# A change to a kernel

A Trainium2 kernel in raw Bass. Each change is traced through the code before it is run; then its result is given, and at the end why.

## The inputs

From the reference program:

~~~python
D_MODEL = 1024
BATCH = 1
SEQ = 256
DEPTH = 2
CHUNK = 64
D_MIX = D_MODEL
D_SSM = D_MIX // 2
SSM_GROUP_DIM = 16
SSM_GROUPS = D_SSM // SSM_GROUP_DIM
SSM_STATE = 64
D_ATTN = D_MIX - D_SSM
HEAD_DIM = 64
N_HEADS = D_ATTN // HEAD_DIM
N_KV_HEADS = 2
GQA_GROUP = N_HEADS // N_KV_HEADS
WINDOW = 128
WINDOW_CHUNKS = WINDOW // CHUNK
D_IN = D_SSM + D_ATTN + 2 * N_KV_HEADS * HEAD_DIM
D_FF = 2816
N_EXPERTS = 8
TOP_K = 2
D_FF_EXPERT = 3584
MOE_BLOCK = 128
N_DENSE = (DEPTH + 1) // 2
N_MOE = DEPTH // 2
RMS_EPS = 1e-6
NEG_INF = -1e30
kernel_name = "hybrid_s5_swa_sink_moe_adaln_trunk"
~~~

The reference program's inputs, by name, type and shape:

~~~text
x: float32 [1, 256, 1024]
c: float32 [1, 1024]
norm_mix_g: float32 [2, 1024]
norm_ffn_g: float32 [2, 1024]
w_ada: float32 [2, 1024, 6144]
b_ada: float32 [2, 6144]
w_in: float32 [2, 1024, 1280]
ssm_lam_re: float32 [2, 32, 64]
ssm_lam_im: float32 [2, 32, 64]
ssm_b_re: float32 [2, 32, 64, 16]
ssm_b_im: float32 [2, 32, 64, 16]
ssm_c_re: float32 [2, 32, 16, 64]
ssm_c_im: float32 [2, 32, 16, 64]
ssm_d: float32 [2, 512]
ssm_log_step: float32 [2, 32]
ssm_w_glu: float32 [2, 512, 512]
attn_sinks: float32 [2, 8]
out_norm_ssm_g: float32 [2, 512]
out_norm_attn_g: float32 [2, 512]
w_out: float32 [2, 1024, 1024]
ffn_w_gate: float32 [1, 1024, 2816]
ffn_w_up: float32 [1, 1024, 2816]
ffn_w_down: float32 [1, 2816, 1024]
moe_w_router: float32 [1, 1024, 8]
moe_w_gate: float32 [1, 8, 1024, 3584]
moe_w_up: float32 [1, 8, 1024, 3584]
moe_w_down: float32 [1, 8, 3584, 1024]
final_norm_g: float32 [1024]
~~~

## The kernel

This version passes the check below. Parts that the changes do not touch are left out, as marked.

~~~python
import math
from contextlib import ExitStack
import concourse.bass as bass
from concourse import mybir
F32 = mybir.dt.float32
F32R = mybir.dt.float32r
I32 = mybir.dt.int32
ALU = mybir.AluOpType
ACT = mybir.ActivationFunctionType
AX = mybir.AxisListType.X
P = 128
D = 1024
KC = D // P
T = 256
TT = T // P
DEPTH = 2
D_SSM, GROUP, STATE = 512, 16, 64
UT = D_SSM // P
PAIRS = (D_SSM // GROUP) * STATE // P
GT = P // GROUP
HD, HEADS, KVH = 64, 8, 2
HPK = HEADS // KVH
CH = 64
NCH = T // CH
D_FF = 2816
FT = D_FF // P
E, F_E = 8, 3584
FE_T = F_E // P
FG = F_E // 512
# ... lines 30 to 37 left out
SLOTS = 7
UNIT = 1024
SPLITS = 4
PER_JOB = 4 * FG + FE_T // 2
UPJ = 2 * PER_JOB
# ... lines 43 to 55 left out
SH_M, SC_M, G_M, SH_F, SC_F, G_F = range(6)
def build(nc, x, small, prm, bc, cst, w_ada, b_ada, w_in, w_glu, w_out, w_gate, w_up, w_down,
          moe_gate, moe_up, moe_down, final_g, out):
    with ExitStack() as ctx:
        sem = lambda name: ctx.enter_context(nc.semaphore(name))
        at = [(nc.sbuf_base + 63) // 64 * 64]
        def place(name, shape, dt=F32, offset=None):
            size = 4
            for n in shape[1:]:
                size *= n
            if offset is None:
                offset = at[0]
                at[0] += (size + 63) // 64 * 64
            return nc.alloc_sbuf_tensor_at(name, shape, dt, offset=offset)
# ... lines 70 to 73 left out
        ring = place("ring", [P, SLOTS, 2048])
        r_split = region(4 * 8192)
        r_tab = region(32768)
        r_blk = region(32768)
        xs = place("xs", [P, TT, D])
        xn = place("xn", [P, TT, D])
        r_hT = region(8192)
# ... lines 81 to 104 left out
        yT = place("yT", [P, 2 * UT, T], offset=r_split)
        uT = place("uT", [P, UT, T], offset=r_split + 8192)
        sig = place("sig", [P, UT, T], offset=r_split + 8192)
        qT = place("qT", [P, HPK, T], offset=r_split + 12288)
        kz = place("kz", [P, KVH, T], offset=r_split + 16384)
        vt = place("vt", [P, 3, P], offset=r_split + 18432)
# ... lines 111 to 117 stand in the diff
        cos_t = place("cos_t", [P, PAIRS, T], offset=r_tab)
        sin_t = place("sin_t", [P, PAIRS, T], offset=r_tab + 16384)
        b_re = place("b_re", [P, PAIRS, P], offset=r_blk)
        b_im = place("b_im", [P, PAIRS, P], offset=r_blk + 8192)
        c_re = place("c_re", [P, PAIRS, P], offset=r_blk + 16384)
        c_im = place("c_im", [P, PAIRS, P], offset=r_blk + 24576)
        z = xn[:, :, :].rearrange("p t (c n) -> p (t c) n", n=512)
        z_re = [z[:, 2 * b, :].rearrange("p (q n) -> p q n", q=2) for b in range(2)]
        z_im = [z[:, 2 * b + 1, :].rearrange("p (q n) -> p q n", q=2) for b in range(2)]
        sc = xn[:, :, :].rearrange("p t (h n) -> p t h n", h=HEADS)
# ... lines 128 to 133 stand in the diff
        w_lo = [place(f"w_lo{i}", [P, UNIT], F32R, offset=r_split + 8192 * i + 4096) for i in range(SPLITS)]
        e_act = place("e_act", [P, F_E], offset=r_tab)
        eT_hi = place("eT_hi", [P, FE_T, P], F32R, offset=r_tab + 14336)
        eT_lo = place("eT_lo", [P, FE_T, P], F32R, offset=r_tab + 28672)
        hg = place("hg", [P, KC, P], offset=r_tab + 43008)
        hg_hi = place("hg_hi", [P, KC, P], F32R, offset=r_tab + 47104)
        hg_lo = place("hg_lo", [P, KC, P], F32R, offset=r_tab + 51200)
# ... lines 141 to 164 left out
        ps = ctx.enter_context(nc.psum_tensor("ps", [P, 8, 512], F32))
# ... lines 166 to 177 left out
        mask_ch = const("mask_ch")
# ... lines 179 to 181 left out
        loaded = [sem(f"slot{i}_loaded") for i in range(SLOTS)]
        c_in, params_in, const_in, x_in, bc_in, gbias_in, fg_in, stored = (
            sem(n) for n in ("c_in", "params_in", "const_in", "x_in", "bc_in", "gbias_in", "fg_in", "stored"))
        c_silu, c_spread = sem("c_silu"), sem("c_spread")
        mod_psum, mod_taken, mod_summed, mod_mix, mod_ffn = (
            sem(n) for n in ("mod_psum", "mod_taken", "mod_summed", "mod_mix", "mod_ffn"))
        x_updated, squares, variance, deviation, normed = (
            sem(n) for n in ("x_updated", "squares", "variance", "deviation", "normed"))
        turned, hT_dve, hT_act = sem("turned"), sem("hT_dve"), sem("hT_act")
# ... lines 191 to 198 stand in the diff
        kz_zero = sem("kz_zero")
# ... lines 200 to 207 stand in the diff
        e_silu, e_prod, e_turned, eT_high, eT_ready = (
            sem(n) for n in ("e_silu", "e_prod", "e_turned", "eT_high", "eT_ready"))
        sel_made, sel_turned, selT_ready, gathered, hg_mod, hg_high, hg_ready = (
            sem(n) for n in ("sel_made", "sel_turned", "selT_ready", "gathered", "hg_mod", "hg_high", "hg_ready"))
        zeroed, y_out, scattered, last_scattered, added = (
            sem(n) for n in ("zeroed", "y_out", "scattered", "last_scattered", "added"))
        dve_step, dve_job, act_step, pool_step = (
            sem(n) for n in ("dve_step", "dve_job", "act_step", "pool_step"))
        def chain(eng, s):
            done = [0]
            def link(ins):
                done[0] += 1
                ins.then_inc(s, 1)
                eng.wait_ge(s, done[0])
            return link
        stream = []
        def cols(w, k0, kn, c0, cn):
            return w.rearrange("(k p) n -> p k n", p=P)[:, k0:k0 + kn, c0:c0 + cn]
# ... lines 226 to 229 left out
        def stream_mod(l, cg):
            for half in range(2):
                if (l, cg) in ON_DVE and (half == 0 or of_dve(l, cg) == KC):
                    used = (mod_summed, ON_DVE.index((l, cg)) + 1)
                else:
                    used = (mod_psum, MODS.index((l, cg)) + 1)
                stream.append((cols(w_ada[l], 4 * half, 4, 512 * cg, 512), (4, 512), used))
            at_mod[l, cg] = len(stream) - 2
        UNITS = [("u", 0), ("u", 1), ("u", 2), ("u", 3), ("q", 0), ("q", 1), ("q", 2), ("q", 3),
                 ("v", 0), ("k", 0), ("v", 1), ("v", 2)]
        def in_chunk(kind, which):
            c = {"u": 0, "q": 4, "k": 8, "v": 9}[kind] + (0 if kind == "v" else which)
# ... lines 242 to 249 stand in the diff
                for cg in range(4):
                    stream_mod(0, cg)
            for i in range(5):
                at_in[l, i] = len(stream)
                last = max(n for n, (kind, which) in enumerate(UNITS) if in_chunk(kind, which)[0] == i)
                stream.append((cols(w_in[l], 0, KC, 256 * i, 256), (KC, 256), (projected, 12 * l + last + 1)))
# ... lines 256 to 264 left out
            if l == 0:
                for g in range(GG):
                    at_gu[g] = len(stream)
                    for i, w in enumerate((w_gate, w_up)):
                        stream.append((cols(w[0], 0, KC, 256 * g, 256), (KC, 256), (e_low, 4 * g + 2 * i + 2)))
                    if g in GU_MODS:
# ... lines 271 to 287 stand in the diff
        block = ctx.enter_context(nc.Block())
        @block.sync
        def _(sp):
            sp.dma_start(smalls[:], small).then_inc(c_in, 16)
            def load(n):
                src, shape, _ = stream[n]
# ... lines 294 to 296 left out
                sp.dma_start(slot(n, shape), src).then_inc(loaded[n % SLOTS], 16)
# ... lines 298 to 301 left out
            def load_job(job, expert, first=False):
                def expert_cols(w, k0, kn, c0, cn):
                    return w[bass.ds(expert, 1)].rearrange("a (k p) n -> p (a k) n", p=P)[:, k0:k0 + kn, c0:c0 + cn]
                for k in range(PER_JOB):
                    if k < 4 * FG:
                        w = (moe_gate, moe_up)[k // 2 % 2][0]
                        src, shape = expert_cols(w, 4 * (k % 2), 4, 512 * (k // 4), 512), (4, 512)
                    else:
                        src, shape = expert_cols(moe_down[0], 2 * (k - 4 * FG), 2, 0, D), (2, D)
                    if first and k < SLOTS:
                        sp.wait_ge(*stream[base + k - SLOTS][2])
                    else:
                        sp.wait_ge(e_low, U0 + UPJ * job + 2 * (k - SLOTS + 1))
                    sp.dma_start(slot(base + k, shape), src).then_inc(loaded[(base + k) % SLOTS], 16)
# ... lines 316 to 350 left out
                    link(ins)
            return ins
        @block.gpsimd
        def _(pool):
# ... lines 355 to 361 stand in the diff
            def make_matrices(l):
# ... lines 363 to 378 stand in the diff
                link(nc.gpsimd.tensor_tensor(t1, cim, ki, ALU.mult))
# ... lines 380 to 387 stand in the diff
                            o, v[:, 4 * u:4 * u + 4, :].unsqueeze(2).to_broadcast([P, 4, GT, GROUP]),
                            mask_st.unsqueeze(3).to_broadcast([P, 4, GT, GROUP]), ALU.mult)
                ins.then_inc(matrices, 1)
            def turn_back(l, j):
                pool.wait_ge(scanned, 8 * l + j + 1)
                if 8 * l + j >= 2:
                    pool.wait_ge(y_psum, 8 * l + j - 1)
                if j == 0:
                    pool.wait_ge(matrices, l + 1)
# ... lines 397 to 407 left out
                nc.gpsimd.tensor_tensor(im, im, st_t[j % 2][:], ALU.add).then_inc(rotated, 1)
# ... lines 409 to 415 left out
            pool.wait_ge(matrices, 1)
# ... lines 417 to 422 left out
            load_gate(gate_m, b_ada[1, G_M * D:(G_M + 1) * D], gbias_in)
            pool.wait_ge(bu_used, 8)
            pool.wait_ge(out_psum, 5)
            pool.wait_ge(mod_psum, 9)
            pool.wait_ge(gbias_in, 48)
            load_gate(gate_f1, b_ada[1, G_F * D:(G_F + 1) * D], gbias_in)
# ... lines 429 to 436 stand in the diff
            load_gate(gate_m, final_g, fg_in)
        @block.scalar
        def _(act):
            link = chain(act, act_step)
# ... lines 441 to 446 left out
                    A(xn[:, t, :], xs[:, t, :], ACT.Square, accum_out=sq_sum[:, t:t + 1]).then_inc(squares, 1)
                    act.wait_ge(variance, 2 * n + t + 1)
                    A(rstd[:, t:t + 1], rstd[:, t:t + 1], ACT.Sqrt).then_inc(deviation, 1)
            def modulate(n):
# ... lines 451 to 456 stand in the diff
            act.dma_start(prms[:], prm).then_inc(params_in, 16)
            act.dma_start(k_st[:], cst).then_inc(const_in, 16)
            act.wait_ge(c_in, 16)
# ... lines 460 to 468 left out
            for l in range(DEPTH):
# ... lines 470 to 475 left out
                for n, (kind, which) in enumerate(UNITS):
                    act.wait_ge(projected, 12 * l + n + 1)
                    if kind == "u":
                        nc.scalar.copy(uT[:, which, :], ps[:, 7, 0:T]).then_inc(proj_out, 1)
                    elif kind == "q":
                        nc.scalar.mul(qT[:, which, :], ps[:, 7, 0:T], HD ** -0.5).then_inc(proj_out, 1)
                    elif kind == "k":
                        act.wait_ge(kz_zero, l + 1)
                        link(nc.scalar.copy(kz[0:HD, 0, :], ps[0:HD, 7, 0:T]))
                        nc.scalar.copy(kz[HD:P, 1, :], ps[HD:P, 7, 0:T]).then_inc(proj_out, 1)
                    else:
                        nc.scalar.copy(vt[:, which, :], ps[:, 7, 0:P]).then_inc(proj_out, 1)
# ... lines 488 to 508 left out
                if l == 0:
                    def high(g, i):
                        src = chunk(act, at_gu[g] + i // 2)
                        act.wait_ge(e_free, 4 * g + i + 1)
                        nc.scalar.copy(w_hi[i][:], src[:, 4 * (i % 2):4 * (i % 2) + 4, :]).then_inc(e_high, 1)
# ... lines 514 to 516 left out
                if l == 0:
                    for half, done in ((0, hT_dve), (1, hT_act)):
                        act.wait_ge(done, 8)
                        nc.scalar.copy(hT_hi[:, 4 * half:4 * half + 4, :],
                                       hT[:, 4 * half:4 * half + 4, :]).then_inc(hT_high, 1)
                    def silu(g):
                        act.wait_ge(e_free, SPLITS + 4 * (g + 1))
                        if g:
                            act.wait_ge(gu_out, g)
                        A(sil[:], ps[:, 2 + 2 * (g % 2), :], ACT.Silu).then_inc(gu_silu, 1)
                    for g in range(GG):
                        for i in range(4):
                            if g or i >= 2:
                                high(g, i)
# ... lines 531 to 536 stand in the diff
            more = act.value_load(over[0:1, 0:1], min_val=0, max_val=1)
            def gathered_high(job):
                for h in range(2):
                    act.wait_ge(hg_mod, 2 * job + h + 1)
                    nc.scalar.copy(hg_hi[:, 4 * h:4 * h + 4, :], hg[:, 4 * h:4 * h + 4, :]).then_inc(hg_high, 1)
            def products_out(job):
                act.wait_ge(e_free, U0 + UPJ * job + SPLITS)
                act.wait_ge(scattered, 2 * job)
                for h in range(2):
                    nc.scalar.copy(y_sb[:, 512 * h:512 * h + 512], ps[:, 6 + h, :]).then_inc(y_out, 1)
            def act_job(job, first=False):
                for k in range(PER_JOB):
                    n = base + k
# ... lines 550 to 556 stand in the diff
                            gathered_high(0)
                            act.wait_ge(zeroed, 1)
                        products_out(job)
                    if k == 6:
                        act.wait_ge(sel_turned, job + 1)
                        nc.scalar.copy(selT[:].rearrange("p t n -> p (t n)"), ps[:, 4, 0:T]).then_inc(selT_ready, 1)
                    g = (k - 5) // 4
                    if (k - 5) % 4 == 0 and 0 <= g < FG:
                        act.wait_ge(e_free, U0 + UPJ * job + SPLITS + 2 * (4 * g + 4))
# ... lines 566 to 585 left out
        def _(dve):
# ... lines 587 to 589 left out
            def norm_tile(n, t):
                one = slice(t, t + 1)
                dve.wait_ge(squares, 2 * n + t + 1)
                TS(rstd[:, one], sq_sum[:, one], 1.0 / D, EPS, ALU.mult, ALU.add).then_inc(variance, 1)
# ... lines 594 to 603 left out
            def take(l, cg):
                m = MODS.index((l, cg))
                dve.wait_ge(mod_psum, m + 1)
                bank = ps[:, mod_bank(m), :]
                if cg // 2 in (G_M, G_F):
                    dve.wait_ge(gbias_in, 32 if l == 0 else 64)
                    dst = (gate_m if cg // 2 == G_M else (gate_f, gate_f1)[l])[:, 512 * (cg % 2):512 * (cg % 2) + 512]
                    ins = TTo(dst, dst, bank, ALU.add)
                else:
                    if m:
                        dve.wait_ge(mod_taken, m)
                    if (l, cg) in ON_DVE:
                        ins = V.tensor_copy(mod_raw[:, 4 * cg:4 * cg + 4], bank[:, 0:4])
                    for i in () if (l, cg) in ON_DVE else range(4):
                        ins = V.tensor_tensor_reduce(mod_diag[:, i, :], bank[:, P * i:P * i + P], ident, 1.0, 0.0,
                                                     ALU.mult, ALU.add, mod_raw[:, 4 * cg + i:4 * cg + i + 1])
                ins.then_inc(mod_taken, 1)
            def sum_mod(l, cg, ks):
                d = ON_DVE.index((l, cg))
                part = mod_acc[:, d % 3, :]
                for k in ks:
                    w = chunk(dve, at_mod[l, cg] + k // 4)[:, k % 4, :]
                    if k == 0:
                        if d >= 3:
                            dve.wait_ge(mod_psum, MODS.index(ON_DVE[d - 3]) + 1)
                        link(TS(part, w, c_act[:, 0:1], None, ALU.mult))
                    elif k < of_dve(l, cg) - 1:
                        link(STT(part, w, c_act[:, k:k + 1], part, ALU.mult, ALU.add))
                    else:
                        STT(part, w, c_act[:, k:k + 1], part, ALU.mult, ALU.add).then_inc(mod_summed, 1)
            def finish_mod(l, which):
                dve.wait_ge(mod_taken, 12 * l + (4 if which == 0 else 10))
                b = par(l, "b_ada").rearrange("p (m k) -> p m k", k=KC)
                raw = mod_raw[:].rearrange("p (m k) -> p m k", k=KC)
                shift, scale = (SH_M, SC_M) if which == 0 else (SH_F, SC_F)
                link(TTo(mod_s[:, which, :], raw[:, shift, :], b[:, shift, :], ALU.add))
                link(STT(mod_a[:, which, :], raw[:, scale, :], 1.0, b[:, scale, :], ALU.add, ALU.add))
                TTo(mod_a[:, which, :], mod_a[:, which, :], par(l, ("g_mix", "g_ffn")[which]),
                    ALU.mult).then_inc((mod_mix, mod_ffn)[which], 1)
                dve.wait_ge((mod_mix, mod_ffn)[which], l + 1)
# ... lines 644 to 649 stand in the diff
            def state_scalars():
                a, b = PRM["lam_re"]
                lre = prms[:, :, a:b]
                a, b = PRM["lam_im"]
                lim = prms[:, :, a:b]
                t1, t2, t3 = sv["t1"][:], sv["t2"][:], sv["t3"][:]
# ... lines 656 to 688 left out
            V.tensor_copy(c_wide[:], c_act[:].unsqueeze(2).to_broadcast([P, KC, P])).then_inc(c_spread, 1)
# ... lines 690 to 694 left out
            for l in range(DEPTH):
# ... lines 696 to 710 left out
                def skip(u):
                    dve.wait_ge(y_psum, 8 * l + 2 * u + 2)
                    d0 = PRM["d_skip"][0] + u
                    STT(yT[:, u, :], uT[:, u, :], prms[:, l, d0:d0 + 1], ps[:, Y_BANK[u % 2], 0:T],
                        ALU.mult, ALU.add).then_inc(y_skip, 1)
                for j in range(8):
# ... lines 717 to 720 left out
                    dve.wait_ge(bu_psum, 8 * l + j + 1)
                    if 8 * l + j >= 2:
                        dve.wait_ge(rotated, 8 * l + j - 1)
# ... lines 724 to 727 left out
                    TTo(rot_b[:], re, sn, ALU.mult).then_inc(bu_used, 1)
                    dve.wait_ge(bu_used, 8 * l + j + 1)
# ... lines 730 to 737 left out
                    ins.then_inc(scanned, 1)
# ... lines 739 to 755 left out
                for t in range(TT):
                    dve.wait_ge(rotated, 8 * l + 7 + t)
# ... lines 758 to 774 left out
                TTo(sig[:], yT[:, 0:UT, :], yT[:, 0:UT, :], ALU.mult).then_inc(ssm_sq, 1)
# ... lines 776 to 785 left out
                for b in range(2):
                    src = ps[:, 6 + b, :].rearrange("p (c j n) -> p j c n", c=2, j=HPK)
                    dst = yT[:, UT:2 * UT, P * b:P * b + P].rearrange("p j (c n) -> p j c n", c=2)
# ... lines 789 to 791 left out
                TTo(sig[:], yT[:, UT:2 * UT, :], yT[:, UT:2 * UT, :], ALU.mult).then_inc(attn_sq, 1)
# ... lines 793 to 799 left out
                TS(head_ss[:, 2:4], ps[:, 5, 0:2], 1.0 / D_SSM, EPS, ALU.mult, ALU.add).then_inc(head_var, 1)
# ... lines 801 to 803 left out
                def join(t, n, bank, rs):
                    part = slice(512 * n, 512 * n + 512)
# ... lines 806 to 808 left out
                for n in range(2):
                    for t in range(TT):
                        dve.wait_ge(out_psum, 5 * l + (1, 1, 2, 3)[2 * n + t])
                        link(join(t, n, 2 * n + t, t))
                for t in range(TT):
                    dve.wait_ge(out_psum, 5 * l + 4 + t)
# ... lines 815 to 817 left out
                if l == 0:
                    def low(g, i):
                        dve.wait_ge(e_high, 4 * g + i + 1)
                        part = ring[:, (at_gu[g] + i // 2) % SLOTS, UNIT * (i % 2):UNIT * (i % 2) + UNIT]
                        TTo(w_lo[i][:], part, w_hi[i][:].bitcast(F32), ALU.subtract).then_inc(e_low, 1)
                    low(0, 0)
                modulate(2 * l + 1)
                if l == 0:
                    low(0, 1)
                    for half in range(2):
                        dve.wait_ge(hT_high, half + 1)
                        part = slice(4 * half, 4 * half + 4)
                        TTo(hT_lo[:, part, :], hT[:, part, :], hT_hi[:, part, :].bitcast(F32),
                            ALU.subtract).then_inc(hT_split, 1)
                    def product(g):
                        dve.wait_ge(gu_silu, g + 1)
                        TTo(a_T[:, 2 * g:2 * g + 2, :].rearrange("p f n -> p (f n)"), sil[:],
                            ps[:, 3 + 2 * (g % 2), :], ALU.mult).then_inc(gu_out, 1)
                    for g in range(GG):
                        for i in range(4):
                            if g or i >= 2:
                                low(g, i)
                            if g - 1 in GU_MODS:
                                sum_mod(*FFN_MODS[GU_MODS.index(g - 1)], (2 * i, 2 * i + 1))
                            if i == 2 and g - 2 in GU_MODS:
                                take(*FFN_MODS[GU_MODS.index(g - 2)])
# ... lines 844 to 858 stand in the diff
                            link(TTo(resid[:, n, :], ps[:, bank, :], gate_f[:, part], ALU.mult))
                            ins = TTo(xs[:, t, part], xs[:, t, part], resid[:, n, :], ALU.add)
                            if n == 0:
                                link(ins)
# ... lines 863 to 872 left out
            TTo(g2[:], top[:, :, 1], top[:, :, 0], ALU.subtract).then_inc(diff, 1)
# ... lines 874 to 880 left out
            TTo(chosen[:, :, 2 * E:], oh1[:, :, 0:1], oh2[:, :, 0:1], ALU.add).then_inc(picked, 1)
# ... lines 882 to 902 left out
            def gathered_mod(job):
                for kc in range(KC):
                    if kc % 4 == 0:
                        dve.wait_ge(gathered, 2 * job + kc // 4 + 1)
                    TS(hg[:, kc, :], ps[:, 2 * (kc // 4), P * (kc % 4):P * (kc % 4) + P],
                       mod_a[:, 1, kc:kc + 1], mod_s[:, 1, kc:kc + 1], ALU.mult, ALU.add).then_inc(
                           hg_mod if kc % 4 == 3 else dve_job, 1)
            def gathered_low(job):
                for h in range(2):
                    dve.wait_ge(hg_high, 2 * job + h + 1)
                    TTo(hg_lo[:, 4 * h:4 * h + 4, :], hg[:, 4 * h:4 * h + 4, :],
                        hg_hi[:, 4 * h:4 * h + 4, :].bitcast(F32), ALU.subtract).then_inc(hg_ready, 1)
            def add_products(job):
                dve.wait_ge(added, 4 * job)
                for t in range(TT):
                    dve.wait_ge(scattered, 2 * job + t + 1)
                    for h in range(2):
                        part = slice(512 * h, 512 * h + 512)
                        STT(acc[:, t, part], ps[:, (4, 5, 1, 3)[2 * t + h], :], gate_of[:, t, bass.ds(job, 1)],
                            acc[:, t, part], ALU.mult, ALU.add).then_inc(added, 1)
            choose(0)
            def dve_one(job, first=False):
                for k in range(PER_JOB):
# ... lines 926 to 933 stand in the diff
                        link(V.memset(selT[:], 0.0))
                        link(V.memset(ps[:, 6:8, :], 0.0))
                        V.memset(acc[:], 0.0).then_inc(zeroed, 1)
                        dve.wait_ge(zeroed, 1)
# ... lines 938 to 944 left out
                    if (k - 10) % 4 == 0 and 0 <= g < FG:
                        dve.wait_ge(eT_high, FG * job + g + 1)
                        hi = eT_hi[:, 4 * g:4 * g + 4, :].rearrange("p f n -> p (f n)").bitcast(F32)
                        TTo(eT_lo[:, 4 * g:4 * g + 4, :].rearrange("p f n -> p (f n)"), ps[:, 4 + g % 2, :], hi,
                            ALU.subtract).then_inc(eT_ready, 1)
# ... lines 950 to 968 left out
            for t in range(TT):
                dve.wait_ge(last_scattered, t + 1)
                for h in range(2):
                    part = slice(512 * h, 512 * h + 512)
# ... lines 973 to 978 left out
        def _(pe):
            M = nc.tensor.matmul
# ... lines 981 to 990 left out
            def mod_ones(l, cg):
# ... lines 992 to 994 left out
                part = mod_acc[:, d % 3, :]
# ... lines 996 to 1024 left out
            for l in range(DEPTH):
                turn(2 * l)
                def project(n):
                    kind, which = UNITS[n]
# ... lines 1029 to 1041 left out
                def drive(j):
                    pe.wait_ge(proj_out, 12 * l + UNITS.index(("u", j // 2)) + 1)
                    pe.wait_ge(matrices, l + 1)
                    if j >= 2:
                        pe.wait_ge(bu_used, 8 * l + j - 1)
# ... lines 1047 to 1050 left out
                    ins.then_inc(bu_psum, 1)
                def read_out(j):
                    pe.wait_ge(rotated, 8 * l + j + 1)
# ... lines 1054 to 1061 left out
                def score():
                    pe.wait_ge(proj_out, 12 * l + UNITS.index(("k", 0)) + 1)
                    pe.wait_ge(bu_used, 8 * (l + 1))
# ... lines 1065 to 1137 left out
                project_out(0, 1, 1).then_inc(out_psum, 1)
                project_out(1, 0, 2).then_inc(out_psum, 1)
                pe.wait_ge(attn_sq, 2 * l + 1)
                sum_squares(5)
                project_out(1, 1, 3).then_inc(out_psum, 1)
                pe.wait_ge(attn_sq, 2 * (l + 1))
                for t in range(TT):
# ... lines 1145 to 1147 left out
                    project_out(3, t, 5 + 2 * t).then_inc(out_psum, 1)
                if l == 0:
                    pe.wait_ge(out_psum, 5)
                    pe.sem_inc(e_free, 2)
                turn(2 * l + 1)
                if l == 0:
                    pe.sem_inc(e_free, SPLITS - 2)
                    for g in range(GG):
                        if g >= 2:
                            pe.wait_ge(gu_out, g - 1)
                        for i in range(4):
                            pe.wait_ge(e_low, 4 * g + i + 1)
                            if g == 0 and i < 2:
                                pe.wait_ge(hT_split, i + 1)
                            hi, lo = (v[i][:].rearrange("p (k n) -> p k n", k=4) for v in (w_hi, w_lo))
                            for kk in range(4):
                                kc = 4 * (i % 2) + kk
                                for f in range(2):
                                    o = ps[:, 2 + 2 * (g % 2) + i // 2, T * f:T * f + T]
                                    part = slice(P * f, P * f + P)
                                    M(o, hi[:, kk, part], hT_hi[:, kc, :], start=(kc == 0 and f == 0), stop=False,
                                      skip_group_check=True)
                                    M(o, hi[:, kk, part], hT_lo[:, kc, :], start=False, stop=False,
                                      skip_group_check=True)
                                    ins = M(o, lo[:, kk, part], hT_hi[:, kc, :], start=False, stop=(kc == KC - 1),
                                            skip_group_check=True)
                            ins.then_inc(e_free, 1)
                        if g - 1 in GU_MODS:
# ... lines 1176 to 1191 stand in the diff
                for i, kc in enumerate(AS_READY):
                    if t == 0:
                        wait_channels(3, kc)
                    ins = M(ps[:, 6, E * t:E * t + E], hT[:, kc, P * t:P * t + P], w_router[:, kc, :],
                            start=(i == 0), stop=(i == KC - 1))
# ... lines 1197 to 1202 left out
            M(ps[:, 7, 2 * E:3 * E], ones, chosen[:, 1, 0:E], start=False, stop=True).then_inc(rank_psum, 1)
# ... lines 1204 to 1221 left out
            def pe_one(job):
                for k in range(PER_JOB):
                    if k < 2:
                        pe.wait_ge(hg_ready, 2 * job + k + 1)
                    if k < 4 * FG:
                        g, which, half = k // 4, k // 2 % 2, k % 2
                        bank = ps[:, 2 * which + g % 2, :]
                        if half == 0 and which == 0 and g == 1:
                            pe.wait_ge(added, 4 * (job + 1))
                        if half == 0 and which == 0 and g >= 2:
# ... lines 1232 to 1238 stand in the diff
                                part = slice(512 * kc, 512 * kc + 512)
                                M(bank, hg_hi[:, kk, :], hi[:, part], start=(kk == 0), stop=False)
                                M(bank, hg_lo[:, kk, :], hi[:, part], start=False, stop=False)
                                ins = M(bank, hg_hi[:, kk, :], lo[:, part], start=False, stop=(kk == KC - 1))
                            ins.then_inc(e_free, 1)
# ... lines 1244 to 1250 stand in the diff
                                pe.wait_ge(eT_ready, FG * job + f // 4 + 1)
                            for h in range(2):
                                part = slice(512 * h, 512 * h + 512)
                                bank = ps[:, 6 + h, :]
                                M(bank, eT_hi[:, f, :], hi[:, part], start=(f == 0), stop=False)
                                M(bank, eT_lo[:, f, :], hi[:, part], start=False, stop=False)
                                ins = M(bank, eT_hi[:, f, :], lo[:, part], start=False, stop=(f == FE_T - 1))
                            ins.then_inc(e_free, 1)
# ... lines 1259 to 1288 left out
def kernel(x, c, norm_mix_g, norm_ffn_g, w_ada, b_ada, w_in, ssm_lam_re, ssm_lam_im,
# ... lines 1290 to 1296 left out
    cols = lambda v: np.asarray(v).reshape(-1, P).T
# ... lines 1298 to 1325 left out
    for name, a in (("x", x), ("small", small), ("prm", prm), ("bc", bc), ("cst", cst), ("w_ada", w_ada),
# ... lines 1327 to 1330 left out
        args.append(nc.dram_tensor(name + "_dram", arrays[name + "_dram"].shape, F32, kind="ExternalInput").ap())
    args.append(nc.dram_tensor("out_dram", (1, T, D), F32, kind="ExternalOutput").ap())
# ... lines 1333 to 1335 left out
~~~

## The check

Each version is built for the chip and then run in the instruction-level simulator with its race detector on. The run must end, and the outputs must be finite and agree with the reference within bounds. A version can fail by a data race, a semaphore race, a deadlock, NaN or inf, wrong values, a read of memory that it has not written, or a refusal by the build. The simulator fills memory that was never written with NaN and refuses most reads of bytes that still belong to an earlier tile. The race detector takes semaphore waits and drains, with what follows from them, as order. Queue order serves between TensorE's matmuls and transposes, except in the row-tile case below; on another engine it does not order a compute instruction's write after an earlier compute instruction's read, whatever the distance. It also counts as data races, when nothing orders them, two engines on one PSUM bank and 32-partition quadrant, reads included; two matmuls from different row tiles of one tiling mode into one bank and quadrant; and two Pool instructions in which different Q7 cores both read or both write the same 16 partitions, the cores being counted from each operand's start partition. A wait on an engine's compute instruction covers its earlier compute instructions. Most reads of SBUF or PSUM bytes last written under another tensor's name are refused, padding included.

## Change 1, to the kernel above

~~~diff
--- before.py
+++ after.py
@@ -111,7 +111,7 @@
         rot_a = place("rot_a", [P, 2, T], offset=r_split + 20480)
         rot_b = place("rot_b", [P, 2, T], offset=r_split + 22528)
         st_t = [place("st_t0", [P, 2, T], offset=r_split + 28672), place("st_t1", [P, 2, T])]
-        bcs = place("bcs", [P, 4, 256], offset=r_split + 24576)
+        bcs = place("bcs", [P, 4, 256], offset=r_hT)
         resid = place("resid", [P, 2, 512], offset=r_split + 20480)
         tab_s = place("tab_s", [P, PAIRS, P], offset=r_split + 24576)
         tab_t = [place("tab_t0", [P, PAIRS, P], offset=r_split), xn[:].rearrange("p t (q n) -> p (t q) n", n=P)]
@@ -128,6 +128,8 @@
         pT = place("pT", [P, TT, HEADS, P], offset=r_hT)
         a_T = place("a_T", [P, FT, T], offset=r_blk)
         hT_hi = place("hT_hi", [P, KC, T], F32R, offset=r_blk + FT * T * 4)
+        a_hi = place("a_hi", [P, 2, 2, T], F32R, offset=r_blk + FT * T * 4)
+        a_lo = place("a_lo", [P, 2, 2, T], F32R, offset=r_blk + FT * T * 4 + 4096)
         hT_lo = place("hT_lo", [P, KC, T], F32R, offset=r_hT)
         sil = place("sil", [P, 2 * T], offset=r_blk + FT * T * 4 + 8192)
         w_hi = [place(f"w_hi{i}", [P, UNIT], F32R, offset=r_split + 8192 * i) for i in range(SPLITS)]
@@ -191,8 +193,8 @@
         projected, proj_out = sem("projected"), sem("proj_out")
         sv_step, sv_angle, sv_trig, sv_ready = (sem(n) for n in ("sv_step", "sv_angle", "sv_trig", "sv_ready"))
         table0, table0_sin, table0_cos, table1 = (sem(n) for n in ("table0", "table0_sin", "table0_cos", "table1"))
-        matrices, bu_psum, bu_used, scanned, rotated = (
-            sem(n) for n in ("matrices", "bu_psum", "bu_used", "scanned", "rotated"))
+        bcs_read, matrices, bu_psum, bu_used, scanned, rotated = (
+            sem(n) for n in ("bcs_read", "matrices", "bu_psum", "bu_used", "scanned", "rotated"))
         y_psum, y_skip, y_gelu = sem("y_psum"), sem("y_skip"), sem("y_gelu")
         glu_psum, glu_sig, ssm_sq, attn_sq, ss_psum = (
             sem(n) for n in ("glu_psum", "glu_sig", "ssm_sq", "attn_sq", "ss_psum"))
@@ -200,8 +202,8 @@
         scores, shifted, exps, probs, probs_T, pT_act, pv_psum = (
             sem(n) for n in ("scores", "shifted", "exps", "probs", "probs_T", "pT_act", "pv_psum"))
         head_var, head_dev, head_ready = sem("head_var"), sem("head_dev"), sem("head_ready")
-        out_psum, hT_high, hT_split, gu_silu, gu_out, down_psum = (
-            sem(n) for n in ("out_psum", "hT_high", "hT_split", "gu_silu", "gu_out", "down_psum"))
+        out_psum, hT_high, hT_split, gu_silu, gu_out, a_high, a_split, down_psum = (
+            sem(n) for n in ("out_psum", "hT_high", "hT_split", "gu_silu", "gu_out", "a_high", "a_split", "down_psum"))
         logits, diff, diff_e, picked, rank_psum, routed = (
             sem(n) for n in ("logits", "diff", "diff_e", "picked", "rank_psum", "routed"))
         e_high, e_low, e_free = sem("e_high"), sem("e_low"), sem("e_free")
@@ -242,8 +244,8 @@
             return c // 2, P * (c % 2)
         FFN_MODS = MODS[10:]
         GG = FT // 2
-        GU_MODS = (0, 2, 3, 5, 6, 8)
-        DOWN_MODS = tuple(range(8))
+        GU_MODS = (0, 2, 3, 4, 6, 7, 8)
+        DOWN_MODS = (0, 1, 2, 3, 4, 6, 7)
         at_mod, at_in, at_glu, at_out, at_gu, at_down = {}, {}, {}, {}, {}, {}
         for l in range(DEPTH):
             if l == 0:
@@ -271,17 +273,17 @@
                         stream_mod(*FFN_MODS[GU_MODS.index(g)])
                 for n in range(GG):
                     at_down[n] = len(stream)
-                    stream.append((cols(w_down[0], 2 * n, 2, 0, D), (2, D), (down_psum, n + 1 + n // (GG - 1))))
+                    stream.append((cols(w_down[0], 2 * n, 2, 0, D), (2, D), (e_low, 4 * GG + 2 * n + 2)))
                     if n in DOWN_MODS:
                         stream_mod(*FFN_MODS[len(GU_MODS) + DOWN_MODS.index(n)])
-        U0 = 4 * GG
+        U0 = 6 * GG
         base = len(stream)
         def slot(n, shape):
             return ring[:, n % SLOTS, :].rearrange("p (a b) -> p a b", a=shape[0])
         def chunk(eng, n):
             eng.wait_ge(loaded[n % SLOTS], 16 * (n // SLOTS + 1))
             return slot(n, stream[n][1])
-        assert PER_JOB % SLOTS == 0 and UPJ % SPLITS == 0 and U0 % SPLITS == 0 and len(FFN_MODS) == len(GU_MODS) + len(DOWN_MODS)
+        assert PER_JOB % SLOTS == 0 and UPJ % SPLITS == 0 and 4 * GG % SPLITS == 0 and len(FFN_MODS) == len(GU_MODS) + len(DOWN_MODS)
         turns = PER_JOB // SLOTS
         def loaded_by(job, k):
             return 16 * ((base + k) // SLOTS + 1) + 16 * turns * job
@@ -355,7 +357,7 @@
             link = chain(pool, pool_step)
             def load_params(l):
                 if l:
-                    pool.wait_ge(gu_out, GG)
+                    pool.wait_ge(e_free, SPLITS + 4 * GG)
                 pool.dma_start(bcs[:], bc[l]).then_inc(bc_in, 16)
             def load_gate(dst, src, s):
                 pool.dma_start(dst[:], src.partition_broadcast(P)).then_inc(s, 16)
@@ -363,16 +365,8 @@
                 pool.wait_ge(bc_in, 16 * (l + 1))
                 pool.wait_ge(const_in, 16)
                 pool.wait_ge(sv_ready, 1)
-                if l:
-                    pool.wait_ge(down_psum, GG + 1)
-                for m, dst in ((0, b_re), (1, b_im)):
-                    o = dst[:].rearrange("p (u q) (b s) -> p u (q b) s", u=UT, b=2)
-                    v = bcs[:, m, :].rearrange("p (u s) -> p u s", u=UT)
-                    nc.gpsimd.tensor_tensor(o, v.unsqueeze(2).to_broadcast([P, UT, GT, STATE]),
-                                            mask_ch.unsqueeze(1).unsqueeze(3).to_broadcast([P, UT, GT, STATE]),
-                                            ALU.mult)
                 cre, cim = (bcs[:, m, :].rearrange("p (q h) -> p q h", h=GROUP) for m in (2, 3))
-                t0, t1 = (st_t[0][:, m, :].rearrange("p (q h) -> p q h", h=GROUP) for m in (0, 1))
+                t0, t1 = (st_t[1][:, m, :].rearrange("p (q h) -> p q h", h=GROUP) for m in (0, 1))
                 kr, ki, nkr, nki = (sv[n][:, l, :].unsqueeze(2).to_broadcast([P, PAIRS, GROUP])
                                     for n in ("cr", "ci", "t1", "t2"))
                 nc.gpsimd.tensor_tensor(t0, cre, kr, ALU.mult)
@@ -380,8 +374,19 @@
                 nc.gpsimd.tensor_tensor(t0, t0, t1, ALU.subtract)
                 nc.gpsimd.tensor_tensor(cre, cre, nki, ALU.mult)
                 link(nc.gpsimd.tensor_tensor(cim, cim, nkr, ALU.mult))
-                link(nc.gpsimd.tensor_tensor(cre, cre, cim, ALU.add))
-                for v, dst in ((t0, c_re), (cre, c_im)):
+                link(nc.gpsimd.tensor_tensor(t1, cre, cim, ALU.add))
+                for m, dst in ((0, b_re), (1, b_im)):
+                    if l:
+                        pool.wait_ge(a_split, 4 * m + 4)
+                    o = dst[:].rearrange("p (u q) (b s) -> p u (q b) s", u=UT, b=2)
+                    v = bcs[:, m, :].rearrange("p (u s) -> p u s", u=UT)
+                    ins = nc.gpsimd.tensor_tensor(o, v.unsqueeze(2).to_broadcast([P, UT, GT, STATE]),
+                                                  mask_ch.unsqueeze(1).unsqueeze(3).to_broadcast([P, UT, GT, STATE]),
+                                                  ALU.mult)
+                ins.then_inc(bcs_read, 1)
+                if l:
+                    pool.wait_ge(e_free, U0 + SPLITS)
+                for v, dst in ((t0, c_re), (t1, c_im)):
                     for u in range(UT):
                         o = dst[:, 4 * u:4 * u + 4, :].rearrange("p q (g h) -> p q g h", h=GROUP)
                         ins = nc.gpsimd.tensor_tensor(
@@ -429,8 +434,8 @@
             pool.wait_ge(turned, 8)
             first_columns(nc.gpsimd, 1, link, range(8), tab_t[1]).then_inc(table1, 1)
             load_params(1)
+            make_matrices(1)
             nc.gpsimd.memset(kz[:], 0.0).then_inc(kz_zero, 1)
-            make_matrices(1)
             for j in range(8):
                 turn_back(1, j)
             pool.wait_ge(x_updated, 6)
@@ -451,6 +456,8 @@
                 which = n % 2
                 act.wait_ge((mod_mix, mod_ffn)[which], n // 2 + 1)
                 act.wait_ge(turned, 4 * (n + 1))
+                if which == 0:
+                    act.wait_ge(bcs_read, n // 2 + 1)
                 for kc in range(4, KC):
                     A(hT[:, kc, :], ps[:, 2 + kc // 2, 256 * (kc % 2):256 * (kc % 2) + 256], ACT.Identity,
                       bias=mod_s[:, which, kc:kc + 1], scale=mod_a[:, which, kc:kc + 1]).then_inc(hT_act, 1)
@@ -531,6 +538,16 @@
                         if g:
                             silu(g - 1)
                     silu(GG - 1)
+                    for n in range(GG):
+                        src = chunk(act, at_down[n])
+                        for i in range(2):
+                            u = 4 * GG + 2 * n + i
+                            act.wait_ge(e_free, u + 1)
+                            nc.scalar.copy(w_hi[u % SPLITS][:], src[:, i, :]).then_inc(e_high, 1)
+                        act.wait_ge(gu_out, GG if n == 0 else n + 1)
+                        if n >= 2:
+                            act.wait_ge(e_free, SPLITS + 4 * GG + 2 * n - 2)
+                        nc.scalar.copy(a_hi[:, n % 2], a_T[:, 2 * n:2 * n + 2, :]).then_inc(a_high, 1)
             act.wait_ge(diff, 1)
             A(g2[:], g2[:], ACT.Exp).then_inc(diff_e, 1)
             act.wait_ge(routed, 1)
@@ -550,7 +567,7 @@
                     act.wait_ge(loaded[n % SLOTS], loaded_by(job, k))
                     for u in (2 * k, 2 * k + 1):
                         act.wait_ge(e_free, U0 + UPJ * job + u + 1)
-                        nc.scalar.copy(w_hi[u % SPLITS][:],
+                        nc.scalar.copy(w_hi[(U0 + u) % SPLITS][:],
                                        ring[:, n % SLOTS, UNIT * (u % 2):UNIT * (u % 2) + UNIT]).then_inc(e_high, 1)
                     if k == 1:
                         if first:
@@ -644,6 +661,8 @@
             def modulate(n):
                 which = n % 2
                 dve.wait_ge(turned, 4 * n + 2)
+                if which == 0:
+                    dve.wait_ge(bcs_read, n // 2 + 1)
                 for kc in range(4):
                     TS(hT[:, kc, :], ps[:, 2 + kc // 2, 256 * (kc % 2):256 * (kc % 2) + 256],
                        mod_a[:, which, kc:kc + 1], mod_s[:, which, kc:kc + 1], ALU.mult, ALU.add).then_inc(hT_dve, 1)
@@ -844,15 +863,23 @@
                         if g:
                             product(g - 1)
                     product(GG - 1)
-                    for i in range(len(GU_MODS), len(FFN_MODS)):
-                        sum_mod(*FFN_MODS[i], range(KC))
-                        if i > len(GU_MODS):
-                            take(*FFN_MODS[i - 1])
-                    take(*FFN_MODS[-1])
+                    for n in range(GG):
+                        for i in range(2):
+                            u = 4 * GG + 2 * n + i
+                            dve.wait_ge(e_high, u + 1)
+                            TTo(w_lo[u % SPLITS][:], ring[:, at_down[n] % SLOTS, UNIT * i:UNIT * i + UNIT],
+                                w_hi[u % SPLITS][:].bitcast(F32), ALU.subtract).then_inc(e_low, 1)
+                        dve.wait_ge(a_high, n + 1)
+                        TTo(a_lo[:, n % 2], a_T[:, 2 * n:2 * n + 2, :], a_hi[:, n % 2].bitcast(F32),
+                            ALU.subtract).then_inc(a_split, 1)
+                        if n - 1 in DOWN_MODS:
+                            sum_mod(*FFN_MODS[len(GU_MODS) + DOWN_MODS.index(n - 1)], range(KC))
+                        if n - 3 in DOWN_MODS:
+                            take(*FFN_MODS[len(GU_MODS) + DOWN_MODS.index(n - 3)])
                     finish_mod(1, 0)
                     finish_mod(1, 1)
                     for t in range(TT):
-                        dve.wait_ge(down_psum, GG + t)
+                        dve.wait_ge(*((down_psum, 1), (e_free, U0 + SPLITS))[t])
                         for n in range(2):
                             bank = (6, 7, 0, 1)[2 * t + n]
                             part = slice(512 * n, 512 * n + 512)
@@ -926,8 +953,8 @@
                     n = base + k
                     for u in (2 * k, 2 * k + 1):
                         dve.wait_ge(e_high, U0 + UPJ * job + u + 1)
-                        TTo(w_lo[u % SPLITS][:], ring[:, n % SLOTS, UNIT * (u % 2):UNIT * (u % 2) + UNIT],
-                            w_hi[u % SPLITS][:].bitcast(F32), ALU.subtract).then_inc(e_low, 1)
+                        TTo(w_lo[(U0 + u) % SPLITS][:], ring[:, n % SLOTS, UNIT * (u % 2):UNIT * (u % 2) + UNIT],
+                            w_hi[(U0 + u) % SPLITS][:].bitcast(F32), ALU.subtract).then_inc(e_low, 1)
                     if k == 0 and first:
                         gathered_mod(0)
                         gathered_low(0)
@@ -1176,16 +1203,24 @@
                             mod_ones(*FFN_MODS[GU_MODS.index(g - 1)])
                     pe.wait_ge(gu_out, GG)
                     pe.wait_ge(mod_taken, 10 + len(GU_MODS))
-                    for n in range(FT // 2):
-                        w = chunk(pe, at_down[n])
-                        for t in range(TT):
-                            for h in range(2):
-                                for k in range(2):
-                                    f = 2 * n + k
-                                    ins = M(ps[:, (6, 7, 0, 1)[2 * t + h], :], a_T[:, f, P * t:P * t + P],
-                                            w[:, k, 512 * h:512 * h + 512], start=(f == 0), stop=(f == FT - 1))
-                            if t == TT - 1 or n == GG - 1:
-                                ins.then_inc(down_psum, 1)
+                    for n in range(GG):
+                        pe.wait_ge(a_split, n + 1)
+                        for k in range(2):
+                            f = 2 * n + k
+                            u = 4 * GG + f
+                            hi, lo = w_hi[u % SPLITS], w_lo[u % SPLITS]
+                            pe.wait_ge(e_low, u + 1)
+                            for t in range(TT):
+                                tokens = slice(P * t, P * t + P)
+                                for h in range(2):
+                                    bank, part = ps[:, (6, 7, 0, 1)[2 * t + h], :], slice(512 * h, 512 * h + 512)
+                                    M(bank, a_hi[:, n % 2, k, tokens], hi[:, part], start=(f == 0), stop=False)
+                                    M(bank, a_lo[:, n % 2, k, tokens], hi[:, part], start=False, stop=False)
+                                    ins = M(bank, a_hi[:, n % 2, k, tokens], lo[:, part],
+                                            start=False, stop=(f == FT - 1))
+                                if f == FT - 1 and t == 0:
+                                    ins.then_inc(down_psum, 1)
+                            ins.then_inc(e_free, 1)
                         if n - 2 in DOWN_MODS:
                             mod_ones(*FFN_MODS[len(GU_MODS) + DOWN_MODS.index(n - 2)])
             for t in range(TT):
@@ -1232,7 +1267,7 @@
                             pe.wait_ge(e_prod, FG * job + g - 1)
                         for i in range(2):
                             u = 2 * k + i
-                            hi, lo = w_hi[u % SPLITS], w_lo[u % SPLITS]
+                            hi, lo = w_hi[(U0 + u) % SPLITS], w_lo[(U0 + u) % SPLITS]
                             pe.wait_ge(e_low, U0 + UPJ * job + u + 1)
                             for kc in range(2):
                                 kk = 4 * half + 2 * i + kc
@@ -1244,7 +1279,7 @@
                     else:
                         for i in range(2):
                             u = 2 * k + i
-                            hi, lo = w_hi[u % SPLITS], w_lo[u % SPLITS]
+                            hi, lo = w_hi[(U0 + u) % SPLITS], w_lo[(U0 + u) % SPLITS]
                             pe.wait_ge(e_low, U0 + UPJ * job + u + 1)
                             f = 2 * (k - 4 * FG) + i
                             if f % 4 == 0:
~~~

### Trace

1. Hunks in order.
- `bcs` moves from r_split+24576 to r_hT (4096 bytes).
- `a_hi` and `a_lo` are added inside r_blk, over `hT_hi`.
- Semaphores `bcs_read`, `a_high`, `a_split` are added.
- GU_MODS becomes 7 entries, DOWN_MODS 7.
- `w_down` chunks are released by `e_low`. U0 goes from 44 to 66.
- Pool: `load_params(1)` waits on `e_free`. `make_matrices` is reordered and its temporaries move to `st_t[1]`. The `kz` memset moves after it.
- ACT: even `modulate` waits on `bcs_read`; down weights and activations are copied to high parts.
- DVE: the same `modulate` wait, low parts, mods interleaved, final waits changed.
- PE: three-product down projection.
- MoE: split index becomes (U0+u)%SPLITS.

2. Byte map of r_blk. `a_T` is 22·1024 = 22528 bytes at 0. `a_hi` is 2·2·256·4 = 4096 at 22528..26624, `a_lo` at 26624..30720, `sil` at 30720..32768. The two new tiles cover `hT_hi` exactly. Is `hT_hi` dead when `a_hi` is first written? ACT ran `silu(GG - 1)`, which waits `e_free` >= 4+44 = 48, so every gate/up matmul has finished. `a_lo` is written after `a_high`, so it inherits that. Closed.

3. Unit counting. PE raises `e_free` by 2+2, then 44 times, then 22 times in the down loop: 70. Unit u waits for u+1, meaning unit u-4 is finished.
- n=0: u=44, slot 0, `e_free` 45, unit 40 finished.
- n=5: u=54, slot 2, value 55, unit 50 finished.
- n=10: u=65, slot 1, value 66, unit 61 finished.
`e_high` and `e_low` reach 66 = U0, so job 0 begins at U0+1 = 67. Unit 66 uses slot 2, and (66+0)%4 = 2 in the ACT, DVE and PE MoE hunks. UPJ%4 is still asserted. The numbering is continuous.

4. `a_hi` reuse. For n=2 ACT waits `e_free` >= 4+44+2 = 50: down iteration 0 has finished, and it read parity 0. For n=10 it waits 66, so iterations 0..8 have finished. `a_lo` follows through `a_high`. PE waits `a_split` n+1 and `e_low` u+1. Both operands of each matmul are F32R, with 512 output columns in one bank. Each of banks 6,7,0,1 has one start, at f=0, and its last product carries stop at f=21.

5. Can the ring deadlock? Down iteration n in DOWN_MODS places three chunks, and a load needs chunk n-7 released. `at_down[3]` is down0+8 (chunks at 0, 3, 6, 9 give down3 = down0+9), so its predecessor is down0+2, a half of mod 0, summed by DVE in iteration 1. DVE iteration n needs down[n] and mod[n-1], four chunks or fewer back. A `w_down` release of 44+2n+2 comes after both low units, each of which waits for ACT's high copy, so both readers are covered. In the gate/up part mod g sits between pair g and pair g+1 and is summed in iteration g+1, also inside seven slots. The +8 above is wrong; down0+9 is the right position, and the conclusion stands.

6. Mod pipeline. DVE sums mod n-1 in iteration n, PE applies n-2, DVE takes n-3.
- n=1: sum of mod 0; its `d - 3` partner is GU mod 6, applied by PE at g=7.
- n=8: sums mod 7.
- n=9: PE applies mod 7.
- n=10: take of mod 7.
All seven are covered. The gate/up takes end at g=10, i=2 for mod 8, before PE's wait for `mod_taken` 17. PE iteration n never needs DVE work beyond iteration n, and ACT iteration n needs PE only through n-2. The waits form no cycle. From `finish_mod`'s counts, m=16 looks like (1, 4), a `gate_m` half. Its `take` waits `gbias_in` 64, which Pool issues behind `out_psum` 5 and `mod_psum` 9, both already met by then. `mod_bank` is left out, so the bank for m=16, now inside gate/up, cannot be verified.

7. `bcs` over r_hT, layer 1. The DMA writes after `e_free` 48, so the PE reads of `hT_lo` have finished, and through `hT_split` and `hT_high` the ACT and DVE reads of `hT`. `bcs_read` rises on the `b_im` instruction, after the links covering the `cre`/`cim` work. `modulate(2)` waits `n // 2 + 1` = 2 on both engines and `modulate(0)` waits 1. Could layer 0 hang? `make_matrices(0)` waits only `bc_in`, `const_in` and `sv_ready`. The call sites before the first `modulate` are left out; nothing printed closes a cycle.

8. Pool order inside `make_matrices`. t0 and t1 are written, link; t0-t1 is formed, `cre` and `cim` are scaled, link; then `t1 = cre + cim`, whose write follows the read of the old t1 by that second link. The c expansion reads t0 and t1 after the third link. In layer 0 the next writer of `st_t[1]` is `turn_back(0, 1)`, after `turn_back(0, 0)` waited `matrices`. Before layer 1, the links in `first_columns` cover the layer 0 accesses. The Trainium skill (GPSIMD engine reference) warns that successive Pool instructions are not a barrier between cores. Here all full-height operands start at partition 0, so each core keeps its own partitions, and the links order the rest.

9. `b_re` and `b_im` over `a_T`. Each n uses 2048 bytes. `b_re` covers n=0..3 and waits `a_split` 4; `b_im` covers n=4..7 and waits 8. PE no longer reads `a_T`, and `a_split` implies both the ACT copy and the DVE subtraction. `c_re` and `c_im` cover the rest of `a_T`, `a_hi`, `a_lo` and `sil`, and wait `e_free` 66+4 = 70, the final matmul.

10. r_split overlays. `kz` lies in `w_hi2`; its memset now follows the 70 wait. The old t0 in `st_t0` would have hit `w_lo3`, and `st_t[1]` has its own bytes. The old `bcs` would have hit `w_hi3`, and it moved. `resid` is r_split+20480..24576, exactly `w_lo2`. DVE writes it after `down_psum` 1 only, with the last t=1 matmuls possibly running. Do they read slot 2? The last units are 64 (slot 0) and 65 (slot 1). Unit 62, slot 2, finished earlier; the Trainium skill (TensorE page) states that matmuls complete in program order. No overlap.

11. PSUM at the end. DVE reads banks 6 and 7 for t=0 while PE writes 0 and 1. No mod is applied at n=10, since 8 is not in DOWN_MODS. For t=1 DVE waits 70. No bank clash.

12. First MoE units now write slots 2 and 3 first, over `kz`, `vt` and the rotation buffers of layer 1. ACT reaches them after `diff` and `routed`, which follow the whole of layer 1. Ordered.

13. Weighing. No fault appears in the printed lines. The riskiest new access is `resid` over `w_lo2` during the final matmuls, closed by `u = 4 * GG + f` with `u % SPLITS` ending at slots 0 and 1. Next is `bcs` over `hT_lo`, closed by `pool.wait_ge(e_free, SPLITS + 4 * GG)`. The remaining doubt is `mod_bank` and the left-out start of Pool and DVE. The forecast is a pass.

Verdict before the run: it passes the check (chance of passing: 84 in 100).

### Result

The version passed the check.

## Why change 1 passed

A near version failed with a data race:

~~~text
RaceCondition: Single-core race (core 0)
WRITE(w_hi3_110) without proper synchronization with prior op WRITE(bcs_90) that updates bc_in to 32, but this WRITE only waited on bc_in >= 16. The prior op is SDMA packets on SWDGE queue 0 (qPoolDynamic) engines 0,1,2,3,4,5,6,7,8,9,10,11,12,13,14,15 (#5 on engine 0).
Prior Instruction I-1228 :  PL DMACopy wait:S[gu_out]>=11 out=[dt.float32@bcs_90_set:[[1024, 128], [1, 1024]]] in=[dt.float32@bc_dram_set+131072:[[1024, 128], [1, 1024]]] queue=qPoolDynamic mode=Copy oob_is_err=True cce_op=AluOpType.bypass single_packet=False ant_dge_precooked=False  update:S[bc_in]+=16
[cut]
~~~

From that version to this one (the hunks that bear on the fault; 2 others are left out):

~~~diff
--- before.py
+++ after.py
@@ -112,5 +112,5 @@
         rot_b = place("rot_b", [P, 2, T], offset=r_split + 22528)
         st_t = [place("st_t0", [P, 2, T], offset=r_split + 28672), place("st_t1", [P, 2, T])]
-        bcs = place("bcs", [P, 4, 256], offset=r_split + 24576)
+        bcs = place("bcs", [P, 4, 256], offset=r_hT)
         resid = place("resid", [P, 2, 512], offset=r_split + 20480)
         tab_s = place("tab_s", [P, PAIRS, P], offset=r_split + 24576)
@@ -194,6 +194,6 @@
         sv_step, sv_angle, sv_trig, sv_ready = (sem(n) for n in ("sv_step", "sv_angle", "sv_trig", "sv_ready"))
         table0, table0_sin, table0_cos, table1 = (sem(n) for n in ("table0", "table0_sin", "table0_cos", "table1"))
-        matrices, bu_psum, bu_used, scanned, rotated = (
-            sem(n) for n in ("matrices", "bu_psum", "bu_used", "scanned", "rotated"))
+        bcs_read, matrices, bu_psum, bu_used, scanned, rotated = (
+            sem(n) for n in ("bcs_read", "matrices", "bu_psum", "bu_used", "scanned", "rotated"))
         y_psum, y_skip, y_gelu = sem("y_psum"), sem("y_skip"), sem("y_gelu")
         glu_psum, glu_sig, ssm_sq, attn_sq, ss_psum = (
@@ -358,5 +358,5 @@
             def load_params(l):
                 if l:
-                    pool.wait_ge(gu_out, GG)
+                    pool.wait_ge(e_free, SPLITS + 4 * GG)
                 pool.dma_start(bcs[:], bc[l]).then_inc(bc_in, 16)
             def load_gate(dst, src, s):
@@ -383,6 +375,17 @@
                 nc.gpsimd.tensor_tensor(cre, cre, nki, ALU.mult)
                 link(nc.gpsimd.tensor_tensor(cim, cim, nkr, ALU.mult))
-                link(nc.gpsimd.tensor_tensor(cre, cre, cim, ALU.add))
-                for v, dst in ((t0, c_re), (cre, c_im)):
+                link(nc.gpsimd.tensor_tensor(t1, cre, cim, ALU.add))
+                for m, dst in ((0, b_re), (1, b_im)):
+                    if l:
+                        pool.wait_ge(a_split, 4 * m + 4)
+                    o = dst[:].rearrange("p (u q) (b s) -> p u (q b) s", u=UT, b=2)
+                    v = bcs[:, m, :].rearrange("p (u s) -> p u s", u=UT)
+                    ins = nc.gpsimd.tensor_tensor(o, v.unsqueeze(2).to_broadcast([P, UT, GT, STATE]),
+                                                  mask_ch.unsqueeze(1).unsqueeze(3).to_broadcast([P, UT, GT, STATE]),
+                                                  ALU.mult)
+                ins.then_inc(bcs_read, 1)
+                if l:
+                    pool.wait_ge(e_free, U0 + SPLITS)
+                for v, dst in ((t0, c_re), (t1, c_im)):
                     for u in range(UT):
                         o = dst[:, 4 * u:4 * u + 4, :].rearrange("p q (g h) -> p q g h", h=GROUP)
@@ -454,4 +457,6 @@
                 act.wait_ge((mod_mix, mod_ffn)[which], n // 2 + 1)
                 act.wait_ge(turned, 4 * (n + 1))
+                if which == 0:
+                    act.wait_ge(bcs_read, n // 2 + 1)
                 for kc in range(4, KC):
                     A(hT[:, kc, :], ps[:, 2 + kc // 2, 256 * (kc % 2):256 * (kc % 2) + 256], ACT.Identity,
@@ -657,4 +662,6 @@
                 which = n % 2
                 dve.wait_ge(turned, 4 * n + 2)
+                if which == 0:
+                    dve.wait_ge(bcs_read, n // 2 + 1)
                 for kc in range(4):
                     TS(hT[:, kc, :], ps[:, 2 + kc // 2, 256 * (kc % 2):256 * (kc % 2) + 256],
~~~

The easiest place to break was the second `bcs` load, which now runs beside the down projection's split buffers. In the near version `bcs` stood at `r_split + 24576`, exactly where `w_hi3` starts (8192·3). Its DMA I-1228 waited only `gu_out` >= 11. ACT's copies of down weights into `w_hi[3]` (units 47, 51, 55, 59, 63) wait on `e_free`. Nothing made them follow that DMA. The message says the write to `w_hi3_110` had `bc_in` >= 16, the layer 0 load, where 32 was needed. Which of those copies it names is not printed; likely unit 47.

The passing version places `bcs` with `offset=r_hT`, outside the split buffers. There the risk is the old contents and the next writer.
- `pool.wait_ge(e_free, SPLITS + 4 * GG)` is 48, so every gate/up matmul that reads `hT_lo` has finished before the DMA.
- `ins.then_inc(bcs_read, 1)` follows the last reads of `bcs`, because the sum now goes to `t1`.
- Both `modulate` functions wait `bcs_read` >= `n // 2 + 1`, which is 2 at n=2, before rewriting `hT`.

The deciding rule is the check's: waits and what follows from them give order. The Trainium skill's DMA page agrees that only the full completion count shows landed data.

The trace in hindsight. The forecast was right. Steps 7 and 10 decided it: step 10 saw that the old `bcs` "would have hit `w_hi3`, and it moved", and step 7 closed the new place on both sides.

False: step 5, "`at_down[3]` is down0+8"; it is down0+9, as the same step then corrects, and the release argument uses 9−7=2.

Step 6's identity of m=16 and its bank rested on a guess and left-out lines. Step 7's layer 0 start and step 8's "links in `first_columns`" also rested on left-out lines. For step 8, the printed `pool.wait_ge(turned, 8)` before that call is likely the firmer cover. The pass settles these doubts for the simulator: no deadlock and no bank clash there. A chip run is not run.

To carry over. When new work extends the life of overlaid buffers, check every DMA into an overlay against both the last reader of the old contents and the next writer under the other name. The DMA's own start wait protects only the first of these.
